# A change to a kernel

A Trainium2 kernel in Tile for eight cores. Each change is traced through the code before it is run; then its result is given, and at the end why.

## The inputs

From the reference program:

~~~python
D_MODEL = 2048
BATCH = 1
SEQ = 256
DEPTH = 1
N_ATTN_HEADS = 8
ATTN_HEAD_DIM = 128
ATTN_WIDTH = N_ATTN_HEADS * ATTN_HEAD_DIM
Q_BLOCK = 128
LRU_WIDTH = D_MODEL // 2
LRU_BLOCKS = 8
LRU_BLOCK = LRU_WIDTH // LRU_BLOCKS
CONV_WIDTH = 4
LRU_C = 8.0
D_FF = ((8 * D_MODEL // 3 + 255) // 256) * 256
N_MOD = 9
EPS = 1e-6
IN_WIDTHS = (ATTN_WIDTH, ATTN_WIDTH, ATTN_WIDTH, LRU_WIDTH, LRU_WIDTH, D_MODEL, D_MODEL)
IN_TOTAL = sum(IN_WIDTHS)
IN_SPLITS = tuple(int(s) for s in np.cumsum(IN_WIDTHS)[:-1])
kernel_name = "hybrid_stickbreak_rglru_macaron_adaln"
_drawn_inputs = setup_float32
def setup_float32(seed: int = 0) -> dict:
    key = jax.random.key(0)
    ks = jax.random.split(key, 24)
    f32 = jnp.float32
    def nrm(k, shape, std):
        return jax.random.normal(k, shape, f32) * std
    u = jax.random.uniform(ks[13], (DEPTH, LRU_WIDTH), f32, 0.9, 0.999)
    a0 = u ** (1.0 / LRU_C)
    lam = jnp.log(a0) - jnp.log1p(-a0)
    return {
        "x": nrm(ks[0], (BATCH, SEQ, D_MODEL), 1.0),
        "c": nrm(ks[1], (BATCH, D_MODEL), 1.0),
        "w_ada": nrm(ks[2], (DEPTH, D_MODEL, N_MOD * D_MODEL), 0.5 * D_MODEL ** -0.5),
        "b_ada": nrm(ks[3], (DEPTH, N_MOD * D_MODEL), 0.01),
        "norm_ffn1": 1.0 + nrm(ks[4], (DEPTH, D_MODEL), 0.01),
        "w_ffn1_in": nrm(ks[5], (DEPTH, D_MODEL, 2 * D_FF), D_MODEL ** -0.5),
        "w_ffn1_out": nrm(ks[6], (DEPTH, D_FF, D_MODEL), D_FF ** -0.5),
        "norm_mix": 1.0 + nrm(ks[7], (DEPTH, D_MODEL), 0.01),
        "w_in": nrm(ks[8], (DEPTH, D_MODEL, IN_TOTAL), D_MODEL ** -0.5),
        "conv_w": nrm(ks[9], (DEPTH, CONV_WIDTH, LRU_WIDTH), CONV_WIDTH ** -0.5),
        "conv_b": nrm(ks[10], (DEPTH, LRU_WIDTH), 0.01),
        "w_rg_gate": nrm(ks[11], (DEPTH, LRU_BLOCKS, LRU_BLOCK, LRU_BLOCK), LRU_BLOCK ** -0.5),
        "b_rg_gate": nrm(ks[12], (DEPTH, LRU_WIDTH), 0.01),
        "w_in_gate": nrm(ks[14], (DEPTH, LRU_BLOCKS, LRU_BLOCK, LRU_BLOCK), LRU_BLOCK ** -0.5),
        "b_in_gate": nrm(ks[15], (DEPTH, LRU_WIDTH), 0.01),
        "lru_lambda": lam,
        "w_branch_attn": nrm(ks[16], (DEPTH, ATTN_WIDTH, D_MODEL), ATTN_WIDTH ** -0.5),
        "w_branch_lru": nrm(ks[17], (DEPTH, LRU_WIDTH, D_MODEL), LRU_WIDTH ** -0.5),
        "w_out": nrm(ks[18], (DEPTH, D_MODEL, D_MODEL), D_MODEL ** -0.5),
        "norm_ffn2": 1.0 + nrm(ks[19], (DEPTH, D_MODEL), 0.01),
        "w_ffn2_in": nrm(ks[20], (DEPTH, D_MODEL, 2 * D_FF), D_MODEL ** -0.5),
        "w_ffn2_out": nrm(ks[21], (DEPTH, D_FF, D_MODEL), D_FF ** -0.5),
        "norm_final": 1.0 + nrm(ks[22], (D_MODEL,), 0.01),
    }
def setup_float32(seed=0):
    import zlib
    import numpy as np
    out = dict(_drawn_inputs(seed))
    spreads = {}
    factors = {'b_ada': 5.525,
     'norm_ffn1': 8.0,
     'norm_mix': 8.0,
     'conv_b': 8.0,
     'w_rg_gate': 2.8,
     'b_rg_gate': 64.0,
     'b_in_gate': 59.212,
     'norm_ffn2': 56.606,
     'norm_final': 31.828}
    for name, (base, spread) in spreads.items():
        noise = np.random.default_rng([zlib.crc32(name.encode()), seed]).standard_normal(out[name].shape)
        drawn = base * np.exp(spread * noise) if base else spread * noise
        out[name] = __import__('jax').numpy.asarray(drawn.astype(out[name].dtype))
    for name, factor in factors.items():
        out[name] = (out[name] * factor).astype(out[name].dtype)
    return out
def setup_inputs():
    return {k: jnp.asarray(v).astype(jnp.bfloat16) for k, v in setup_float32(0).items()}
~~~

## The kernel

This version passes the check below.

~~~python
from concourse import mybir
import concourse.bass as bass
from concourse.masks import make_lower_triangular, make_upper_triangular
F32 = mybir.dt.float32
BF = mybir.dt.bfloat16
U16 = mybir.dt.uint16
ALU = mybir.AluOpType
ACT = mybir.ActivationFunctionType
ET = mybir.EngineType
D = 2048
NT = 256
DFF = 5632
FC = 704
EPS = 1e-6
GROUP = [list(range(8))]
SCALE = 128 ** -0.5
WINDOW = 2.6
def input_shard_spec():
    return {"w_ffn1_out": (None, ("core_a", "core_b", "hbm"), None)}
def kernel(tc, ins, outs):
    nc = tc.nc
    V, S, T, G, SP = nc.vector, nc.scalar, nc.tensor, nc.gpsimd, nc.sync
    pida = S.partition_id()
    pidv = V.partition_id()
    pidg = G.partition_id()
    def slot(eng, v):
        return eng.snap(nc.s_assert_within(v, 0, 7, skip_runtime_bounds_check_because="core index below 8"))
    x_to = [slot(S, ((pida * 2) & 7) + i) for i in range(2)]
    q_to = [slot(S, (pida * 3 + i) & 7) for i in range(3)]
    xr_of = slot(T, T.partition_id() >> 1)
    gr_of = slot(S, (pida >> 1) + 4)
    q_of = slot(V, (pidv * 43) >> 7)
    k_of = slot(V, ((pidv + 8) * 43) >> 7)
    v_of = slot(G, ((pidg + 16) * 43) >> 7)
    wdmas = []
    small = []
    tiles = {}
    stream = []
    state = {"hold": None}
    def issue(out, in_, cost):
        d = SP.dma_start(out=out, in_=in_)
        def after(dep, why):
            tc.add_manual_dep(d.ins, dep.ins.name, mybir.DependencyInfo(mybir.DependencyClass.Sync, mybir.DependencyReason.DATA), reason=why)
        tot = 0
        for dep, c in reversed(wdmas):
            tot += c
            if tot >= WINDOW:
                after(dep, "load window")
                break
        if state["hold"] is not None:
            after(state["hold"], "exchange first")
            state["hold"] = None
        wdmas.append((d, cost))
        if small and len(wdmas) > 24 and len(wdmas) % 3 == 0:
            small.pop(0)()
    def wload(key, alloc, parts):
        def pieces(out, in_):
            n = 2
            for e in in_.shape:
                n *= e
            c = n / 330e3 * (2 if in_.shape[-1] < 256 else 1)
            if c > 0.91:
                h = in_.shape[1] // 2
                ix = (slice(None),) * (len(in_.shape) - 2)
                return pieces(out[(slice(None), slice(0, h)) + ix], in_[(slice(None), slice(0, h)) + ix]) + pieces(
                    out[(slice(None), slice(h, 2 * h)) + ix], in_[(slice(None), slice(h, 2 * h)) + ix])
            return [(out, in_, c)]
        def start():
            tiles[key] = alloc()
            ps = [p for o, i in parts(tiles[key]) for p in pieces(o, i)]
            stream[0:1] = [(key, lambda p=p: issue(*p), p[2]) for p in ps]
        stream.append((key, None, start))
    def step():
        if stream[0][1] is None:
            stream[0][2]()
        key, fn, c = stream.pop(0)
        fn()
        return c
    def feed(us):
        t = 0.0
        while stream and t < us:
            t += step()
    def through(key):
        while any(e[0] == key for e in stream):
            step()
    def hold(ins):
        state["hold"] = ins
    def get(key):
        while any(e[0] == key for e in stream):
            step()
        return tiles[key]
    from contextlib import ExitStack
    with ExitStack() as es:
        pool = es.enter_context(tc.tile_pool(name="sb", bufs=1))
        wp = es.enter_context(tc.tile_pool(name="wp", bufs=1))
        acc = es.enter_context(tc.tile_pool(name="acc", bufs=6, space=bass.MemoryType.PSUM))
        mis = es.enter_context(tc.tile_pool(name="mis", bufs=2, space=bass.MemoryType.PSUM))
        es.enter_context(tc.manual_schedule(engines={ET.PE, ET.SP, ET.Pool, ET.Activation, ET.DVE}))
        def sb(name, shape, dt=F32, tag=None, bufs=1):
            if tag is None:
                return pool.tile(shape, dt, name=name)
            return pool.tile(shape, dt, name=name, tag=tag, bufs=bufs)
        def w8(name, shape):
            return wp.tile(shape, BF, name=name, tag="w8", bufs=4)
        def wslot(name, shape, tag, dt=BF):
            return wp.tile(shape, dt, name=name, tag=tag, bufs={"finA": 4, "finB": 4, "fout": 6, "wa": 6}[tag])
        def pacc(name, shape=(128, 512), dt=F32):
            return acc.tile(list(shape), dt, name=name, tag="acc", bufs=6)
        def pmis(name, shape=(128, 512), dt=F32):
            return mis.tile(list(shape), dt, name=name, tag="mis", bufs=2)
        shg = [sb(f"shg{i}", [128, 8, 2], BF) for i in range(3)]
        ey = [sb(f"ey{t}", [128, 8, 272], BF) for t in range(2)]
        rv = [sb(f"rv{t}", [128, 8, 256], BF) for t in range(2)]
        ya, yl = rv
        em = [sb(f"em{t}", [128, 8, 256], BF) for t in range(2)]
        hx = [sb(f"hx{t}", [128, 8, 256], BF) for t in range(2)]
        hg = rv + em + hx
        stg = [sb(f"stg{i}", [128, 8, 2]) for i in range(3)]
        cc = es.enter_context(tc.collective(
            replica_groups=GROUP,
            shared_outs=[t[:] for t in shg + ey + hg + stg],
            sems=25,
        ))
        semi = iter(range(25))
        pend = []
        def xchg(dst, src, repeat=None, rearrange=None, more=None):
            if more is not None:
                s = pend[0][0] if pend else cc.sems[next(semi)]
                pend.append((s, cc.remote_dma_broadcast_einops(dst, src, remote_sem=s, repeat=repeat), dst))
                if not more:
                    cc.wait_inc(s, sum(p[1] for p in pend), acquire=[p[2] for p in pend])
                    pend.clear()
                return
            s = cc.sems[next(semi)]
            if repeat:
                inc = cc.remote_dma_broadcast_einops(dst, src, remote_sem=s, repeat=repeat)
            else:
                inc = cc.remote_dma_broadcast_einops(dst, src, remote_sem=s, rearrange=rearrange)
            cc.wait_inc(s, inc, acquire=[dst])
        AG = "R p f -> S p R f"
        A2A = "R p S f -> S p R f"
        vcc = sb("vcc", [16, 128], BF)
        SP.dma_start(out=vcc[:], in_=ins["c"][0].rearrange("(k d) -> k d", d=128))
        vb = sb("vb", [20, 128], BF)
        S.dma_start(out=vb[0:18, :], in_=ins["b_ada"][0].rearrange("(m d) -> m d", d=D)[:, bass.ds(pida * 256, 256)].rearrange("m (t d) -> m t d", t=2))
        S.dma_start(out=vb[18:20, :], in_=ins["norm_ffn1"][0][bass.ds(pida * 256, 256)].rearrange("(t d) -> t d", t=2))
        vr = sb("vr", [14, 128], BF)
        def sload(out, in_):
            small.append(lambda: SP.dma_start(out=out, in_=in_))
        wada = ins["w_ada"][0].rearrange("(k p) c -> p k c", p=128)
        def load_ada(m):
            for hf in range(2):
                wload(("ada", m, hf), lambda: wslot(f"ada{m}{hf}", [128, 8, 256], "wa"),
                      lambda t, hf=hf: [(t[:], wada[:, hf * 8:hf * 8 + 8, bass.ds(pid * 256 + m * D, 256)])])
        def load_in(which):
            wi = ins[f"w_{which}_in"][0].rearrange("(k p) c -> p k c", p=128)
            for i in range(4):
                ks = slice(4 * i, 4 * i + 4)
                wload((which, "a", i), lambda i=i: wslot(f"{which}a{i}", [128, 4, 768], "finA"),
                      lambda t, ks=ks: [(t[:, h:h + 2, g * 384:(g + 1) * 384], wi[:, ks.start + h:ks.start + h + 2, bass.ds(pid * FC + g * DFF, 384)]) for h in (0, 2) for g in range(2)])
            for i in range(4):
                ks = slice(4 * i, 4 * i + 4)
                wload((which, "b", i), lambda i=i: wslot(f"{which}b{i}", [128, 4, 640], "finB"),
                      lambda t, ks=ks: [
                          (t[:, :, 0:320], wi[:, ks, bass.ds(pid * FC + 384, 320)]),
                          (t[:, :, 384:640], wi[:, ks, bass.ds(pid * FC + DFF + 384, 256)]),
                          (t[:, :, 320:384], wi[:, ks, bass.ds(pid * FC + DFF + 640, 64)])])
        def in_lhs(which, k, g, j):
            t = get((which, "a" if j < 3 else "b", k // 4))
            c0 = g * 384 + j * 128 if j < 3 else {(0, 3): 0, (0, 4): 128, (2, 5): 256, (1, 3): 384, (1, 4): 512}[(g, j)]
            return t[:, k % 4, c0:c0 + 128]
        xsrc = ins["x"][0].rearrange("(u p) d -> p u d", p=128)
        win = ins["w_in"][0].rearrange("(k p) c -> p k c", p=128)
        wo1 = ins["w_ffn1_out"][0]
        def load_out1(i):
            wload(("ffn1", "o", i), lambda: wslot(f"ffn1o{i}", [128, D], "fout"),
                  lambda t: [(t[:], wo1[i * 128:i * 128 + 128, :])] if i < 5 else [(t[64:128, :], wo1[640:704, :])])
        load_out1(0)
        wload("xo", lambda: sb("xo", [128, 2, 256], BF), lambda t: [(t[:], xsrc[:, :, bass.ds(pid * 256, 256)])])
        load_ada(1)
        load_ada(0)
        load_in("ffn1")
        for i in range(1, 6):
            load_out1(i)
        for m in (2, 4, 3):
            load_ada(m)
        for n in ("r", "i"):
            g = ins["w_rg_gate" if n == "r" else "w_in_gate"]
            wload(("wgt", n), lambda n=n: sb(f"wgt{n}", [128, 128], BF), lambda t, g=g: [(t[:], g[0, bass.ds(pid, 1), :, :].rearrange("o c d -> c (o d)"))])
        for h in range(2):
            wload(("wx", h), lambda h=h: wslot(f"wx{h}", [128, 8, 256], "finB"), lambda t, h=h: [(t[:], win[:, h * 8:h * 8 + 8, bass.ds(pid * 256 + 3072, 256)])])
        for h in range(2):
            wload(("wqkv", h), lambda h=h: wslot(f"wqkv{h}", [128, 8, 384], "finA"), lambda t, h=h: [(t[:], win[:, h * 8:h * 8 + 8, bass.ds(pid * 384, 384)])])
        for i in range(2):
            wload(("wg", i), lambda i=i: w8(f"wg{i}", [128, 16, 256]), lambda t, i=i: [(t[:], win[:, :, bass.ds(pid * 256 + 5120 + i * D, 256)])])
        wload("wb", lambda: w8("wb", [128, 2, 8, 256]),
              lambda t: [(t[:, i, :, :], ins[n][0].rearrange("(k p) c -> p k c", p=128)[:, :, bass.ds(pid * 256, 256)]) for i, n in enumerate(["w_branch_attn", "w_branch_lru"])])
        wload("wo", lambda: w8("wo", [128, 16, 256]), lambda t: [(t[:], ins["w_out"][0].rearrange("(k p) c -> p k c", p=128)[:, :, bass.ds(pid * 256, 256)])])
        for m in (5, 7, 6):
            load_ada(m)
        load_in("ffn2")
        wo2 = ins["w_ffn2_out"][0].rearrange("(r h) d -> h r d", r=8)
        for j in range(6):
            if j == 4:
                load_ada(8)
            p0 = 64 if j == 5 else 0
            wload(("ffn2", "o", j), lambda j=j: wslot(f"ffn2o{j}", [128, 8, 256], "fout"),
                  lambda t, j=j, p0=p0: [(t[p0:128, :, :], wo2[j * 128:j * 128 + 128 - p0, :, bass.ds(pid * 256, 256)])])
        get(("ffn1", "o", 0))
        pid = SP.partition_id()
        for i, n in enumerate(["norm_mix", "norm_ffn2"]):
            sload(vr[2 * i:2 * i + 2, :], ins[n][0][bass.ds(pid * 256, 256)].rearrange("(t d) -> t d", t=2))
        sload(vr[4:6, :], ins["norm_final"][bass.ds(pid * 256, 256)].rearrange("(t d) -> t d", t=2))
        sload(vr[6:10, :], ins["conv_w"][0][:, bass.ds(pid * 128, 128)])
        for i, n in enumerate(["conv_b", "b_rg_gate", "b_in_gate", "lru_lambda"]):
            sload(vr[10 + i:11 + i, :], ins[n][:, bass.ds(pid * 128, 128)])
        xo = get("xo")
        through(("ada", 0, 1))
        feed(1.1)
        ident = sb("ident", [128, 128], BF)
        identf = sb("identf", [128, 128])
        G.memset(identf[:], 1.0)
        G.affine_select(out=identf[:], in_=identf[:], compare_op=ALU.is_equal, fill=0.0, base=0, pattern=[[-1, 128]], channel_multiplier=1)
        ltri = sb("ltri", [128, 128])
        make_lower_triangular(nc, ltri[:], -1.0, diag=True)
        negm = sb("negm", [128, 128], BF)
        make_lower_triangular(nc, negm[:], -1e30, diag=True)
        mhalf = sb("mhalf", [128, 2])
        V.memset(mhalf[:], -0.5)
        onesf = sb("onesf", [128, 128])
        V.memset(onesf[:], 1.0)
        nonesf = sb("nonesf", [128, 128])
        V.memset(nonesf[:], -1.0)
        onesb = sb("onesb", [128, 128], BF)
        V.memset(onesb[:], 1.0)
        V.tensor_copy(ident[:], identf[:])
        wsrc = sb("wsrc", [128, 256], BF)
        V.memset(wsrc[:], 0.0)
        warm = sb("warm", [128, 2])
        S.activation(warm[:], mhalf[:], ACT.Silu)
        pv = pmis("pv", [128, 36], BF)
        T.transpose(pv[:, 0:16], vcc[:], ident[0:16, 0:16])
        vT = sb("vT", [128, 64])
        cf = sb("cf", [128, 16])
        S.activation(cf[:], pv[:, 0:16], ACT.Silu)
        cact = sb("cact", [128, 16, 2], BF)
        V.tensor_copy(cact[:, :, 0], cf[:])
        V.tensor_sub(cact[:, :, 1], cf[:], cact[:, :, 0])
        def bada(m):
            return vT[:, 16 + 2 * m:18 + 2 * m]
        mods = sb("mods", [128, 18])
        fill = []
        def ada_later(m, then=None):
            ps = []
            def one(t, k):
                if not ps:
                    ps.append(pmis(f"pada{m}", [128, 2, 2]))
                T.matmul(ps[0][:, t, :], lhsT=get(("ada", m, k // 8))[:, k % 8, t * 128:(t + 1) * 128], rhs=cact[:, k, :], start=(t == 0 and k == 0), stop=(k == 15), skip_group_check=True)
            def end():
                V.tensor_add(mods[:, 2 * m:2 * m + 2], ps[0][:, :, 0], bada(m))
                V.tensor_add(mods[:, 2 * m:2 * m + 2], ps[0][:, :, 1], mods[:, 2 * m:2 * m + 2])
                if then:
                    then()
            for k in range(16):
                for t in range(2):
                    fill.append(lambda t=t, k=k: one(t, k))
            fill.append(end)
        def tick(n=1):
            for _ in range(n):
                if fill:
                    fill.pop(0)()
        def ada(m):
            ada_later(m)
            tick(33)
        def keep_warm(n, f=0):
            ps = pmis("pwarm", (128, 256))
            for i in range(n):
                T.matmul(ps[:], lhsT=ident[:], rhs=wsrc[:], start=True, stop=True)
                tick(f)
        spot = sb("spot", [128, 8])
        V.memset(spot[:, bass.ds(k_of, 1)], 0.0)
        spot2 = sb("spot2", [128, 8])
        G.memset(spot2[:, bass.ds(v_of, 1)], 0.0)
        sv = sb("sv", [128, 2])
        dg = sb("dg", [128, 2, 2, 128], BF)
        rstd = sb("rstd", [128, 256])
        def expand(cols, out, name):
            for u in range(2):
                V.tensor_scalar(out=dg[:, 0, u, :], in0=identf[:], scalar1=cols[:, u:u + 1], scalar2=None, op0=ALU.mult)
            for u in range(2):
                V.scalar_tensor_tensor(out=dg[:, 1, u, :], in0=identf[:], scalar=cols[:, u:u + 1], in1=dg[:, 0, u, :], op0=ALU.mult, op1=ALU.subtract)
            ps = pmis(name, (128, 256))
            for i in range(2):
                T.matmul(ps[:], lhsT=onesb[:], rhs=dg[:, i, :, :].rearrange("p a b -> p (a b)"), start=(i == 0), stop=(i == 1))
            S.copy(out, ps[:])
        def expand_rstd(name):
            G.tensor_tensor(out=sv[:], in0=sv[:], in1=mhalf[:], op=ALU.pow)
            expand(sv, rstd[:], name)
        zs = [sb(f"zs{t}", [128, 256], BF) for t in range(2)]
        sq = [sb(f"sq{t}", [128, 256], BF) for t in range(2)]
        def finish_h(h, t, ps, gate, base, pm, pst):
            ga, ba = pm
            z = V.scalar_tensor_tensor(out=zs[t][:], in0=ps, scalar=ga[:, t:t + 1], in1=ba[:, t, :], op0=ALU.mult, op1=ALU.add)
            xchg(ey[t][:, :, 0:256], zs[t][:], repeat=AG)
            return z
        def finish_stat(h, t, ps, gate, base, pst):
            V.scalar_tensor_tensor(out=h[:, t, :], in0=ps, scalar=gate[:, t:t + 1], in1=base[:, t, :], op0=ALU.mult, op1=ALU.add)
            stat(h[:, t, :], t, pst)
        def premul(gate, base, a):
            ga = sb(f"ga{len(pre)}", [128, 2])
            V.tensor_mul(ga[:], gate[:], a[:])
            ba = sb(f"ba{len(pre)}", [128, 2, 256], tag="ba", bufs=1)
            for t in range(2):
                V.tensor_scalar(out=ba[:, t, :], in0=base[:, t, :], scalar1=a[:, t:t + 1], scalar2=None, op0=ALU.mult)
            pre.append((ga, ba))
            return ga, ba
        pre = []
        def send_z(h, t, a, pst):
            V.tensor_scalar(out=zs[t][:], in0=h, scalar1=a[:, t:t + 1], scalar2=None, op0=ALU.mult)
            xchg(ey[t][:, :, 0:256], zs[t][:], repeat=AG)
            stat(h, t, pst)
        def stat(h, t, pst):
            S.activation(sq[t][:], h, ACT.Square)
            for u in range(2):
                T.matmul(pst[:, u:u + 1], lhsT=sq[t][:, u * 128:(u + 1) * 128], rhs=onesb[:, 0:1], start=(t == 0 and u == 0), stop=(t == 1), skip_group_check=True)
        def send_stat(pst, i):
            s = sb(f"sts{i}", [128, 2])
            d = V.tensor_scalar(out=s[:], in0=pst[:], scalar1=1.0 / D, scalar2=EPS / 8, op0=ALU.mult, op1=ALU.add)
            xchg(stg[i][:], s[:], repeat=AG)
            return d
        def make_rstd(i):
            V.tensor_reduce(out=sv[:], in_=stg[i][:].rearrange("p r u -> p u r"), axis=mybir.AxisListType.X, op=ALU.add)
            expand_rstd(f"prs{i}")
        def send_shift(i, m):
            s = sb(f"shs{i}", [128, 2], BF)
            d = V.tensor_copy(s[:], mods[:, 2 * m:2 * m + 2])
            xchg(shg[i][:], s[:], repeat=AG)
            return d
        def put_shift(i):
            for t in range(2):
                V.tensor_copy(ey[t][:, :, 256:257], shg[i][:, :, t:t + 1])
        T.transpose(pv[:, 16:36], vb[:], ident[0:20, 0:20])
        V.tensor_copy(vT[:, 16:36], pv[:, 16:36])
        pxo = pmis("pxo", [128, 2, 256], BF)
        for t in range(2):
            for u in range(2):
                T.transpose(pxo[:, t, u * 128:(u + 1) * 128], xo[:, u, t * 128:(t + 1) * 128], ident[:])
        xTo = sb("xTo", [128, 2, 256], BF)
        S.copy(xTo[:], pxo[:])
        ada(1)
        a1 = sb("a1", [128, 2])
        V.scalar_tensor_tensor(out=a1[:], in0=mods[:, 2:4], scalar=1.0, in1=vT[:, 34:36], op0=ALU.add, op1=ALU.mult)
        pst = pacc("pstx", (128, 2))
        for t in range(2):
            send_z(xTo[:, t, :], t, a1, pst)
        send_stat(pst, 0)
        ada_later(0)
        keep_warm(14, 2)
        tick(99)
        hold(send_shift(0, 0))
        keep_warm(10)
        put_shift(0)
        G1 = [(0, 0), (1, 0), (0, 1), (1, 1), (0, 2), (1, 2)]
        G2 = [(0, 3), (1, 3), (0, 4), (1, 4), (2, 5)]
        b2 = sb("b2", [128, 16])
        hid = [sb(f"hid{j}", [128, 256], BF) for j in range(6)]
        sil = [sb(f"sil{j}", [128, 256]) for j in range(3)]
        def in_group(which, tiles, order, mid=None, tail=0):
            pss = [pacc(f"p2{g}{j}", (128, 257)) for g, j in tiles]
            n = len(tiles)
            seq = [(i, a) for i in range(16 - tail) for a in range(n)]
            for p in range(0, n, 2):
                seq += [(i, a) for i in range(16 - tail, 16) for a in range(p, min(n, p + 2))]
            for i, a in seq:
                if mid and i == 13:
                    mid()
                    mid = None
                t, r = order[i]
                g, j = tiles[a]
                T.matmul(pss[a][:], lhsT=in_lhs(which, 2 * r + t, g, j), rhs=ey[t][:, r, 0:257], start=(i == 0), stop=(i == 15), skip_group_check=True)
            return pss
        def evac2(psg, psu, j):
            S.copy(b2[:, 2 * j:2 * j + 1], psg[:, 256:257])
            S.copy(b2[:, 2 * j + 1:2 * j + 2], psu[:, 256:257])
            ug = pool.tile([128, 256], F32, name=f"f2g{j}", tag="unsc", bufs=4)
            V.tensor_mul(ug[:], psg[:, 0:256], rstd[:])
            s = sil[j % 3]
            S.activation(s[:], ug[:], ACT.Silu, bias=b2[:, 2 * j:2 * j + 1])
            uu = pool.tile([128, 256], F32, name=f"f2u{j}", tag="unsc", bufs=4)
            V.tensor_mul(uu[:], psu[:, 0:256], rstd[:])
            V.scalar_tensor_tensor(out=hid[j][:], in0=uu[:], scalar=b2[:, 2 * j + 1:2 * j + 2], in1=s[:], op0=ALU.add, op1=ALU.mult)
        gfb = sb("gfb", [128, 256])
        def small_cols():
            while small:
                small.pop(0)()
            pv2 = pmis("pv2", [128, 14], BF)
            T.transpose(pv2[:], vr[:], ident[0:14, 0:14])
            V.tensor_copy(vT[:, 50:64], pv2[:])
        TR = [(t, r) for t in range(2) for r in range(8)]
        RT = [(t, r) for r in range(8) for t in range(2)]
        def ffn_in(which, mid, order=TR, between=None, sent=None, after=None):
            pss = in_group(which, [(0, 0), (1, 0), (0, 1), (1, 1), (0, 2), (1, 2)], order, mid, tail=4)
            for j in range(3):
                evac2(pss[2 * j], pss[2 * j + 1], j)
                if sent:
                    sent(j)
            if between:
                between()
            tl = [(0, 3), (1, 3), (0, 4), (1, 4), (2, 5)]
            pss = {}
            seq = [(i, a) for i in range(8) for a in (0, 1)] + [(i, a) for i in range(8) for a in (2, 3, 4)]
            seq += [(i, a) for i in range(8, 13) for a in range(5)]
            seq += [(i, a) for g in ((0, 1), (2, 3), (4,)) for i in range(13, 16) for a in g]
            for i, a in seq:
                if a not in pss:
                    pss[a] = pacc(f"p2{tl[a][0]}{tl[a][1]}", (128, 257))
                t, r = order[i]
                T.matmul(pss[a][:], lhsT=in_lhs(which, 2 * r + t, *tl[a]), rhs=ey[t][:, r, 0:257], start=(i == 0), stop=(i == 15), skip_group_check=True)
                if i == 15 and a in (1, 3):
                    j = 3 + a // 2
                    evac2(pss[a - 1], pss[a], j)
                    if sent:
                        sent(j)
                    if after:
                        after(j)
            pm = pss[4]
            S.copy(b2[:, 10:11], pm[:, 256:257])
            um = pool.tile([128, 256], F32, name="f2m", tag="unsc", bufs=4)
            V.tensor_mul(um[:], pm[:, 0:256], rstd[:])
            S.activation(sil[2][64:128, :], um[0:64, :], ACT.Silu, bias=b2[0:64, 10:11])
            V.scalar_tensor_tensor(out=hid[5][64:128, :], in0=um[64:128, :], scalar=b2[64:128, 10:11], in1=sil[2][64:128, :], op0=ALU.add, op1=ALU.mult)
            if sent:
                sent(5)
        ffn_in("ffn1", lambda: make_rstd(0), order=RT, after=lambda j: small_cols() if j == 4 else None)
        cdg = sb("cdg", [128, 4, 128], BF)
        for j in range(4):
            V.tensor_scalar(out=cdg[:, j, :], in0=ident[:], scalar1=vT[:, 56 + j:57 + j], scalar2=None, op0=ALU.mult)
        hb = sb("hb", [128, 2])
        spl = sb("spl", [128, 3])
        V.tensor_scalar(out=hb[:], in0=vT[:, 61:63], scalar1=0.5, scalar2=None, op0=ALU.mult)
        S.activation(spl[:, 0:1], vT[:, 63:64], ACT.Softplus, scale=-1.0)
        V.tensor_scalar(out=spl[:, 1:2], in0=spl[:, 0:1], scalar1=-4.0, scalar2=None, op0=ALU.mult)
        V.tensor_scalar(out=spl[:, 2:3], in0=spl[:, 0:1], scalar1=4.0, scalar2=None, op0=ALU.mult)
        part = em
        def out_dims(t, f=0, at=None):
            pss = {}
            seq = [(q, j2, k) for k in range(4) for q in range(4) for j2 in range(2)] + [(q, j2, k) for q in range(4) for k in (4, 5) for j2 in range(2)] if t == 0 else [(q, j2, k) for q in range(4) for j2 in range(2) for k in range(6)]
            left = {}
            for n, (q, j2, k) in enumerate(seq):
                if at and n in at:
                    at[n]()
                own = t == 1 and q == 3
                b = (q, j2) if own else q
                if b not in pss:
                    pss[b] = pacc(f"po{t}{q}{j2}")
                    left[b] = 6 if own else 12
                o = 0 if own else j2 * 256
                c0 = (2 * (2 * q + j2) + t) * 128
                p0 = 64 if k == 5 else 0
                T.matmul(pss[b][:, o:o + 256], lhsT=get(("ffn1", "o", k))[p0:128, c0:c0 + 128], rhs=hid[k][p0:128, :], start=(k == 0 and o == 0), stop=(k == 5), skip_group_check=True)
                tick(f)
                left[b] -= 1
                if left[b] == 0:
                    if own:
                        d = (S.copy if j2 == 0 else V.tensor_copy)(part[t][:, 2 * q + j2, :], pss[b][:, 0:256])
                    elif q % 2 == 0:
                        S.copy(part[t][:, 2 * q:2 * q + 2, :], pss[b][:])
                    else:
                        d = V.tensor_copy(part[t][:, 2 * q:2 * q + 2, :], pss[b][:])
            xchg(rv[t][:], part[t][:], rearrange=A2A)
            return d
        def rs_sum(t, name):
            ps = pmis(name, (128, 256))
            for r in range(8):
                T.matmul(ps[:], lhsT=ident[:], rhs=rv[t][:, r, :], start=(r == 0), stop=(r == 7))
            return ps
        g1h = sb("g1h", [128, 2])
        a2 = sb("a2", [128, 2])
        pm1 = []
        def after2():
            V.tensor_scalar(out=g1h[:], in0=mods[:, 4:6], scalar1=0.5, scalar2=None, op0=ALU.mult)
        def after4():
            V.scalar_tensor_tensor(out=a2[:], in0=mods[:, 8:10], scalar=1.0, in1=vT[:, 50:52], op0=ALU.add, op1=ALU.mult)
            pm1.append(premul(g1h, xTo, a2))
        d0 = out_dims(0)
        through(("ada", 4, 1))
        feed(1.5)
        hold(d0)
        ada_later(2, after2)
        ada_later(4, after4)
        through(("ada", 3, 1))
        feed(4.6)
        h1 = sb("h1", [128, 2, 256])
        def first_half():
            tick(99)
            ps0 = rs_sum(0, "rs0")
            z0 = finish_h(h1, 0, ps0[:], g1h, xTo, pm1[0], pst)
            hold(z0)
            finish_h1(0, ps0)
        def finish_h1(t, ps):
            V.scalar_tensor_tensor(out=h1[:, t, :], in0=ps[:], scalar=g1h[:, t:t + 1], in1=xTo[:, t, :], op0=ALU.mult, op1=ALU.add)
        ada_later(3, lambda: send_shift(1, 3))
        d1 = out_dims(1, 3, {36: first_half})
        hold(d1)
        through(("wqkv", 1))
        put_shift(1)
        pq = {}
        def mix_mm(key, w, ts, rs=range(8)):
            if key not in pq:
                pq[key] = pacc(f"pq{key}", (128, 257))
            for t in ts:
                for r in rs:
                    T.matmul(pq[key][:], lhsT=w(2 * r + t), rhs=ey[t][:, r, 0:257], start=(t == 0 and r == 0), stop=(t == 1 and r == 7), skip_group_check=True)
        def x_mm(t):
            for i in range(2):
                mix_mm(f"x{i}", lambda k: get(("wx", k // 8))[:, k % 8, i * 128:(i + 1) * 128], (t,))
        def qkv_mm(t, which=range(3), rs=range(8)):
            for i in which:
                mix_mm(f"q{i}", lambda k: get(("wqkv", k // 8))[:, k % 8, i * 128:(i + 1) * 128], (t,), rs)
        def gate_mm(n):
            mix_mm(f"g{n}", lambda k: get(("wg", n // 2))[:, k, (n % 2) * 128:(n % 2) * 128 + 128], (0, 1))
        bq = sb("bq", [128, 16])
        tg = [sb(f"tg{n}", [128, 256], tag="tsig", bufs=4) for n in range(4)]
        def shift_col(key, c, sc=1.0):
            S.mul(bq[:, c:c + 1], pq[key][:, 256:257], sc)
        def unscale(key):
            u = pool.tile([128, 1, 256], F32, name=f"un{key}", tag="unsc", bufs=4)
            V.tensor_mul(u[:, 0, :], pq[key][:, 0:256], rstd[:])
            return u
        def to_slot(key, c, dst, slot):
            u = unscale(key)
            return S.activation(dst[:, bass.ds(slot, 1), :], u[:], ACT.Identity, bias=bq[:, c:c + 1])
        def gate_evac(n):
            shift_col(f"g{n}", 5 + n, 0.5)
            u = unscale(f"g{n}")
            S.activation(tg[n][:], u[:, 0, :], ACT.Tanh, bias=bq[:, 5 + n:6 + n], scale=0.5)
        pst = pacc("pst0", (128, 2))
        stat(h1[:, 0, :], 0, pst)
        x_mm(0)
        ps1 = rs_sum(1, "rs1")
        z1 = finish_h(h1, 1, ps1[:], g1h, xTo, pm1[0], pst)
        finish_h1(1, ps1)
        qkv_mm(0, rs=range(4))
        stat(h1[:, 1, :], 1, pst)
        hold(send_stat(pst, 1))
        qkv_mm(0, rs=range(4, 8))
        S.activation(warm[:], mhalf[:], ACT.Tanh)
        x_mm(1)
        for i in range(2):
            shift_col(f"x{i}", i)
        qkv_mm(1, (0,))
        make_rstd(1)
        for i in range(2):
            dx = to_slot(f"x{i}", i, em[0], x_to[i])
        xchg(hx[0][:], em[0][:], rearrange=A2A)
        feed(5.6)
        hold(dx)
        qkv_mm(1, (1, 2))
        for i in range(3):
            shift_col(f"q{i}", 2 + i)
            dq = to_slot(f"q{i}", 2 + i, em[1], q_to[i])
        xchg(hx[1][:], em[1][:], rearrange=A2A)
        feed(0.8)
        hold(dq)
        feed(4.4)
        gate_mm(0)
        pc = pmis("pc", (128, 1, 256))
        for j in (3, 2, 1, 0):
            T.matmul(pc[:, :, 3 - j:256], lhsT=cdg[:, j, :], rhs=hx[0][:, bass.ds(xr_of, 1), 0:253 + j], start=(j == 3), stop=(j == 0), skip_group_check=True)
        xcb = sb("xcb", [128, 256], BF)
        V.tensor_scalar(out=xcb[:], in0=pc[:, 0, :], scalar1=vT[:, 60:61], scalar2=None, op0=ALU.add)
        xc = sb("xc", [128, 1, 256])
        V.tensor_scalar(out=xc[:], in0=pc[:], scalar1=vT[:, 60:61], scalar2=None, op0=ALU.add)
        gx = sb("gx", [128, 1, 256], tag="tlru", bufs=6)
        S.copy(gx[:], hx[0][:, bass.ds(gr_of, 1), :])
        gx, xc = gx[:, 0, :], xc[:, 0, :]
        g2t = sb("g2t", [128, 256], tag="tlru", bufs=6)
        G.tensor_mul(g2t[:], gx, gx)
        G.tensor_scalar(out=g2t[:], in0=g2t[:], scalar1=0.044715, scalar2=1.0, op0=ALU.mult, op1=ALU.add)
        G.tensor_mul(g2t[:], g2t[:], gx)
        gts = []
        for i in range(2):
            ps = pmis(f"plg{i}", (128, 256))
            T.matmul(ps[:], lhsT=get(("wgt", "ri"[i]))[:], rhs=xcb[:], start=True, stop=True)
            o = sb(f"lg{i}", [128, 256], tag="tlru", bufs=6)
            S.activation(o[:], ps[:], ACT.Tanh, bias=hb[:, i:i + 1], scale=0.5)
            gts.append(o)
        keep_warm(10)
        aa = sb("aa", [128, 256], tag="tlru", bufs=6)
        S.activation(aa[:], gts[0][:], ACT.Exp, scale=spl[:, 1:2], bias=spl[:, 1:2])
        th = sb("th", [128, 256], tag="tlru", bufs=6)
        S.activation(th[:], gts[0][:], ACT.Tanh, scale=spl[:, 2:3], bias=spl[:, 2:3])
        qT = sb("qT", [128, 1, 256], BF)
        kT = sb("kT", [128, 1, 256], BF)
        V.tensor_scalar(out=qT[:], in0=hx[1][:, bass.ds(q_of, 1), :], scalar1=SCALE, scalar2=None, op0=ALU.mult)
        V.tensor_copy(kT[:], hx[1][:, bass.ds(k_of, 1), :])
        vTt = sb("vTt", [128, 1, 256], BF)
        G.tensor_copy(vTt[:], hx[1][:, bass.ds(v_of, 1), :])
        qT, kT = qT[:, 0, :], kT[:, 0, :]
        V.scalar_tensor_tensor(out=xc, in0=gts[1][:], scalar=1.0, in1=xc, op0=ALU.add, op1=ALU.mult)
        t1 = sb("t1", [128, 256], tag="tlru", bufs=6)
        V.tensor_mul(t1[:], aa[:], aa[:])
        V.scalar_tensor_tensor(out=t1[:], in0=t1[:], scalar=1.0, in1=th[:], op0=ALU.add, op1=ALU.mult)
        S.activation(g2t[:], g2t[:], ACT.Tanh, scale=0.7978845608028654)
        S.activation(t1[:], t1[:], ACT.Sqrt)
        pz = pacc("pz", (128, 384))
        T.matmul(pz[:, 0:256], lhsT=kT[:, 0:128], rhs=qT, start=True, stop=False, skip_group_check=True)
        T.matmul(pz[:, 256:384], lhsT=kT[:, 128:256], rhs=qT[:, 128:256], start=False, stop=False, skip_group_check=True)
        T.matmul(pz[:, 0:128], lhsT=ident[:], rhs=negm[:], start=False, stop=False, skip_group_check=True)
        T.matmul(pz[:, 256:384], lhsT=ident[:], rhs=negm[:], start=False, stop=False, skip_group_check=True)
        gate_mm(1)
        spz = sb("spz", [128, 3, 128])
        S.activation(spz[:].rearrange("p a b -> p (a b)"), pz[:], ACT.Softplus)
        S.activation(warm[:], mhalf[:], ACT.Exp)
        V.scalar_tensor_tensor(out=gx, in0=g2t[:], scalar=1.0, in1=gx, op0=ALU.add, op1=ALU.mult)
        V.tensor_mul(xc, xc, t1[:])
        hl = sb("hl", [128, 256], tag="tlru", bufs=6)
        V.tensor_tensor_scan(out=hl[:], data0=aa[:], data1=xc, initial=0.0, op0=ALU.mult, op1=ALU.add)
        ylo = sb("ylo", [128, 256], BF)
        dy = V.scalar_tensor_tensor(out=ylo[:], in0=hl[:], scalar=0.25, in1=gx, op0=ALU.mult, op1=ALU.mult)
        xchg(yl[:], ylo[:], repeat=AG)
        hold(dy)
        feed(2.2)
        pvt = pmis("pvt", [128, 2, 128], BF)
        for b in range(2):
            T.transpose(pvt[:, b, :], vTt[:, 0, b * 128:(b + 1) * 128], ident[:])
        vtok = sb("vtok", [128, 2, 128], BF)
        V.tensor_copy(vtok[:], pvt[:])
        T.matmul(pz[:, 0:256], lhsT=ltri[:], rhs=spz[:, 0:2, :], start=False, stop=False, skip_group_check=True)
        T.matmul(pz[:, 128:256], lhsT=nonesf[:], rhs=spz[:, 2, :], start=False, stop=True, skip_group_check=True)
        T.matmul(pz[:, 256:384], lhsT=ltri[:], rhs=spz[:, 2, :], start=False, stop=True, skip_group_check=True)
        wz = sb("wz", [128, 384], BF)
        S.activation(wz[:], pz[:], ACT.Exp)
        expand(vT[:, 54:56], gfb[:], "pgf")
        gate_mm(2)
        pya = pmis("pya", (128, 256))
        T.matmul(pya[:], lhsT=vtok[:, 0, :], rhs=wz[:, 0:256], start=True, stop=False, skip_group_check=True)
        T.matmul(pya[:, 128:256], lhsT=vtok[:, 1, :], rhs=wz[:, 256:384], start=False, stop=True, skip_group_check=True)
        yao = sb("yao", [128, 256], BF)
        dya = V.tensor_copy(yao[:], pya[:])
        xchg(ya[:], yao[:], repeat=AG)
        hold(dya)
        feed(4.6)
        gate_mm(3)
        for n in (2, 3, 0, 1):
            gate_evac(n)
        mg = [sb(f"mg{t}", [128, 256], BF) for t in range(2)]
        def branch(i, t, src):
            ps = pacc(f"pb{i}{t}", (128, 256))
            for r in range(8):
                T.matmul(ps[:], lhsT=get("wb")[:, i, r, t * 128:(t + 1) * 128], rhs=src[:, r, :], start=(r == 0), stop=(r == 7))
            V.scalar_tensor_tensor(out=tg[2 * i + t][:], in0=tg[2 * i + t][:], scalar=1.0, in1=ps[:], op0=ALU.add, op1=ALU.mult)
        g2h = sb("g2h", [128, 2])
        a3 = sb("a3", [128, 2])
        pm2 = []
        def after5():
            V.tensor_scalar(out=g2h[:], in0=mods[:, 10:12], scalar1=0.5, scalar2=None, op0=ALU.mult)
        def after7():
            V.scalar_tensor_tensor(out=a3[:], in0=mods[:, 14:16], scalar=1.0, in1=vT[:, 52:54], op0=ALU.add, op1=ALU.mult)
        def after57():
            after5()
            after7()
            pm2.append(premul(g2h, h1, a3))
        for t in range(2):
            branch(1, t, yl)
        for t in range(2):
            branch(0, t, ya)
            dm = V.tensor_add(mg[t][:], tg[t][:], tg[2 + t][:])
            xchg(em[t][:], mg[t][:], repeat=AG)
        hold(dm)
        through(("ada", 6, 1))
        feed(1.0)
        ada_later(5)
        ada_later(7, after57)
        keep_warm(6, 11)
        tick(99)
        wo = get("wo")
        pw = [pacc(f"pw{t}", (128, 256)) for t in range(2)]
        def out_mm(t, seq):
            for r, n in seq:
                T.matmul(pw[n][:], lhsT=wo[:, 2 * r + t, n * 128:(n + 1) * 128], rhs=em[t][:, r, 0:256], start=(t == 0 and r == 0), stop=(t == 1 and r == 7), skip_group_check=True)
        out_mm(0, [(r, n) for r in range(8) for n in range(2)])
        out_mm(1, [(r, n) for n in range(2) for r in range(8)])
        h2 = sb("h2", [128, 2, 256])
        for t in range(2):
            dz = finish_h(h2, t, pw[t][:], g2h, h1, pm2[0], None)
        pst = pmis("pst1", (128, 2))
        ada_later(6)
        keep_warm(8, 4)
        tick(99)
        hold(send_shift(2, 6))
        for t in range(2):
            V.scalar_tensor_tensor(out=h2[:, t, :], in0=pw[t][:], scalar=g2h[:, t:t + 1], in1=h1[:, t, :], op0=ALU.mult, op1=ALU.add)
        keep_warm(6)
        stat(h2[:, 0, :], 0, pst)
        keep_warm(2)
        stat(h2[:, 1, :], 1, pst)
        put_shift(2)
        send_stat(pst, 2)
        h2k = sb("h2k", [128, 2, 256])
        ph = pmis("ph", (128, 2, 256))
        for u in range(2):
            for t in range(2):
                T.transpose(ph[:, u, t * 128:(t + 1) * 128], h2[:, t, u * 128:(u + 1) * 128], identf[:])
        S.copy(h2k[:], ph[:])
        def send_hid(j):
            p0 = 64 if j == 5 else 0
            xchg(hg[j][p0:128, :, :], hid[j][p0:128, :], repeat=AG, more=None if j == 3 else j not in (2, 5))
        g3b = sb("g3b", [128, 256], tag="tlru", bufs=6)
        ffn_in("ffn2", lambda: make_rstd(2), order=RT, sent=send_hid)
        pso = [pacc(f"pt{u}", (128, 256)) for u in range(2)]
        seq = [(k, h, u) for u in range(2) for k in range(4) for h in range(2)] + [(k, h, u) for u in range(2) for k in (4, 5) for h in range(2)]
        for k, h, u in seq:
            if (k, h, u) == (4, 0, 0):
                ada(8)
                dgf = sb("dgf", [128, 2, 128], tag="tlru", bufs=6)
                for t in range(2):
                    V.tensor_scalar(out=dgf[:, t, :], in0=identf[:], scalar1=mods[:, 16 + t:17 + t], scalar2=0.5, op0=ALU.mult, op1=ALU.mult)
            if (k, h, u) == (4, 1, 0):
                pg3 = pmis("pg3", (128, 256))
                T.matmul(pg3[:], lhsT=onesf[:], rhs=dgf[:].rearrange("p a b -> p (a b)"), start=True, stop=True)
                S.copy(g3b[:], pg3[:])
            p0 = 64 if k == 5 else 0
            for r in range(4 * h, 4 * h + 4):
                T.matmul(pso[u][:], lhsT=hg[k][p0:128, r, u * 128:(u + 1) * 128], rhs=get(("ffn2", "o", k))[p0:128, r, :], start=(k == 0 and r == 0), stop=(k == 5 and r == 7))
        S.activation(spot[:, 0:1], onesf[:, 0:1], ACT.Sqrt)
        res = [w8(f"res{u}", [128, D]) for u in range(2)]
        ssf = sb("ssf", [128, 2, 10])
        for u in range(2):
            h3 = sb(f"h3{u}", [128, 256], tag="tsig", bufs=4)
            V.tensor_mul(h3[:], pso[u][:], g3b[:])
            V.tensor_add(h3[:], h3[:], h2k[:, u, :])
            fo = sb(f"fo{u}", [128, 264], BF)
            j3 = sb(f"j3{u}", [128, 256], tag="tsig", bufs=4)
            S.activation(j3[:], h3[:], ACT.Square, scale=D ** -0.5, accum_out=fo[:, 256:258].bitcast(F32))
            V.tensor_mul(fo[:, 0:256], h3[:], gfb[:])
            xchg(ey[u][:, :, 0:258].bitcast(U16), fo[:, 0:258].bitcast(U16), repeat=AG)
        for u in range(2):
            V.tensor_scalar(out=ssf[:, u, 2:10], in0=ey[u][:, :, 256:258].bitcast(F32).rearrange("p r o -> p (r o)"), scalar1=EPS / 8, scalar2=0.0, op0=ALU.add, op1=ALU.add, accum_out=ssf[:, u, 0:1])
            S.activation(ssf[:, u, 0:1], ssf[:, u, 0:1], ACT.Sqrt)
            V.reciprocal(ssf[:, u, 1:2], ssf[:, u, 0:1])
            for eng, r0, r1 in ((V, 0, 2), (S, 6, 8), (V, 2, 4), (V, 4, 6)):
                o = res[u][:, r0 * 256:r1 * 256].rearrange("p (r d) -> p r d", r=r1 - r0)
                if eng is not S:
                    eng.tensor_scalar(out=o, in0=ey[u][:, r0:r1, 0:256], scalar1=ssf[:, u, 1:2], scalar2=None, op0=ALU.mult)
                else:
                    S.mul(o, ey[u][:, r0:r1, 0:256], ssf[:, u, 1:2])
            for c0, c1 in ((0, 1024), (1024, 2048)) if u == 0 else ((0, 512), (512, 1024), (1536, 2048), (1024, 1536)):
                SP.dma_start(out=outs[0][0, u * 128:(u + 1) * 128, c0:c1], in_=res[u][:, c0:c1])
~~~

## The check

Each version is built for the chip and then run in the instruction-level simulator with its race detector on. The run must end, and the outputs must be finite and agree with the reference within bounds. A version can fail by a data race, a semaphore race, a deadlock, NaN or inf, wrong values, a read of memory that it has not written, or a refusal by the build. The simulator fills memory that was never written with NaN and refuses most reads of bytes that still belong to an earlier tile. Tile gives a tile its slot at its first write; tiles of one tag take their slots in the order in which the code first writes them, while other ready work may be reordered; a deadlock over slots is found when the kernel is built.

## Change 1, to the kernel above

~~~diff
--- before.py
+++ after.py
@@ -148,8 +148,8 @@
         def sload(out, in_):
             small.append(lambda: SP.dma_start(out=out, in_=in_))
         wada = ins["w_ada"][0].rearrange("(k p) c -> p k c", p=128)
-        def load_ada(m):
-            for hf in range(2):
+        def load_ada(m, hfs=(0, 1)):
+            for hf in hfs:
                 wload(("ada", m, hf), lambda: wslot(f"ada{m}{hf}", [128, 8, 256], "wa"),
                       lambda t, hf=hf: [(t[:], wada[:, hf * 8:hf * 8 + 8, bass.ds(pid * 256 + m * D, 256)])])
         def load_in(which):
@@ -201,8 +201,8 @@
         load_in("ffn2")
         wo2 = ins["w_ffn2_out"][0].rearrange("(r h) d -> h r d", r=8)
         for j in range(6):
-            if j == 4:
-                load_ada(8)
+            if j in (4, 5):
+                load_ada(8, (j - 4,))
             p0 = 64 if j == 5 else 0
             wload(("ffn2", "o", j), lambda j=j: wslot(f"ffn2o{j}", [128, 8, 256], "fout"),
                   lambda t, j=j, p0=p0: [(t[p0:128, :, :], wo2[j * 128:j * 128 + 128 - p0, :, bass.ds(pid * 256, 256)])])
@@ -229,6 +229,8 @@
         V.memset(mhalf[:], -0.5)
         onesf = sb("onesf", [128, 128])
         V.memset(onesf[:], 1.0)
+        halff = sb("halff", [128, 128])
+        V.memset(halff[:], 0.5)
         nonesf = sb("nonesf", [128, 128])
         V.memset(nonesf[:], -1.0)
         onesb = sb("onesb", [128, 128], BF)
@@ -709,16 +711,26 @@
         g3b = sb("g3b", [128, 256], tag="tlru", bufs=6)
         ffn_in("ffn2", lambda: make_rstd(2), order=RT, sent=send_hid)
         pso = [pacc(f"pt{u}", (128, 256)) for u in range(2)]
-        seq = [(k, h, u) for u in range(2) for k in range(4) for h in range(2)] + [(k, h, u) for u in range(2) for k in (4, 5) for h in range(2)]
+        seq = [(k, h, u) for u in range(2) for k in range(4) for h in range(2)] + [(k, h, u) for k in (4,) for h in range(2) for u in range(2)] + [(5, h, u) for u in range(2) for h in range(2)]
+        pa8 = pmis("pada8", [128, 2, 2])
+        dgf = sb("dgf", [128, 2, 128], tag="tlru", bufs=6)
+        def ada8(hf):
+            for t in range(2):
+                for k in range(8 * hf, 8 * hf + 8):
+                    T.matmul(pa8[:, t, :], lhsT=get(("ada", 8, hf))[:, k % 8, t * 128:(t + 1) * 128], rhs=cact[:, k, :], start=(t == 0 and k == 0), stop=(k == 15), skip_group_check=True)
         for k, h, u in seq:
             if (k, h, u) == (4, 0, 0):
-                ada(8)
-                dgf = sb("dgf", [128, 2, 128], tag="tlru", bufs=6)
+                ada8(0)
+            if (k, h, u) == (5, 0, 0):
+                ada8(1)
+                b8 = bada(8)
                 for t in range(2):
-                    V.tensor_scalar(out=dgf[:, t, :], in0=identf[:], scalar1=mods[:, 16 + t:17 + t], scalar2=0.5, op0=ALU.mult, op1=ALU.mult)
-            if (k, h, u) == (4, 1, 0):
+                    V.scalar_tensor_tensor(out=mods[:, 16 + t:17 + t], in0=pa8[:, t, 0:1], scalar=b8[:, t:t + 1], in1=pa8[:, t, 1:2], op0=ALU.add, op1=ALU.add)
+                V.tensor_scalar(out=dgf[:, 0, :], in0=identf[:], scalar1=mods[:, 16:17], scalar2=None, op0=ALU.mult)
+                S.mul(dgf[:, 1, :], identf[:], mods[:, 17:18])
+            if (k, h, u) == (5, 0, 1):
                 pg3 = pmis("pg3", (128, 256))
-                T.matmul(pg3[:], lhsT=onesf[:], rhs=dgf[:].rearrange("p a b -> p (a b)"), start=True, stop=True)
+                T.matmul(pg3[:], lhsT=halff[:], rhs=dgf[:].rearrange("p a b -> p (a b)"), start=True, stop=True)
                 S.copy(g3b[:], pg3[:])
             p0 = 64 if k == 5 else 0
             for r in range(4 * h, 4 * h + 4):
~~~

### Trace

1. Hunks in order.
 - `load_ada` gains `hfs`. It touches only which `("ada", m, hf)` stream entries are queued (tag "wa", 6 slots of 4096 B per partition).
 - The ffn2 loop queues half 0 of ada 8 before `o4` and half 1 before `o5`.
 - New tile `halff`, [128,128] fp32, 512 B per partition.
 - `seq` reorders the k=4 and k=5 trips. `pa8` (tag "mis") and `dgf` (tag "tlru") are named before the loop, and `ada8(hf)` is new.
 - At (4,0,0) half 0 is multiplied. At (5,0,0) come half 1, `mods[:, 16:18]` through `scalar_tensor_tensor`, and `dgf` on two engines. At (5,0,1) come `pg3` with `halff` and the copy to `g3b`.

2. Load stream. The old tail was o3, ada8/0, ada8/1, o4, o5; the new one is o3, ada8/0, o4, ada8/1, o5. Does a closure pick up the wrong `m`? `m` is a parameter of the call, and `hf=hf` is bound by default. `(j - 4,)` gives (0,) and (1,). Both keys exist once, so `get(("ada", 8, hf))` finds them.

3. Could the slots of "wa" lock? The last tiles are ada5, ada7, ada6 (six), then 8/0 and 8/1, which replace 5/0 and 5/1. Those are consumed in `keep_warm(6, 11)`, long before the k=4 trips. The "fout" tiles of ffn2 replace the ffn1 tiles in the same order as before. `get` at (4,0,0) pulls 8/0 and then o4; at (5,0,0) it pulls 8/1 and then o5. This agrees with the stream order, so no load waits on a later matmul.

4. Is there room for `halff`? Bytes per partition, with 32-byte padding.
 - Pool wp: 4·8192 + 4·6144 + 4·5120 + 6·4096 + 6·4096 = 126976.
 - Pool sb, exchange buffers: 96 + 8704 + 24576 + 192 = 33568.
 - Vectors, xo, wgt: 2304. Constants before the change: 3328. mhalf, warm, vT, cf, cact, mods, spots, sv: 640.
 - dg, rstd, zs, sq: 4096. ga, ba: 2112. sts, shs: 192. xTo, a1: 1056.
 - b2, hid, sil, unsc, gfb: 11328. cdg, hb, spl: 1088. g1h, a2, h1: 2112. bq, tsig: 4160.
 - xcb, xc, tlru: 7680. qT, kT, vTt: 1536. spz, ylo, vtok, wz, yao, mg: 4864. g2h, a3, h2, h2k: 4160. fo, ssf: 1184.
 - The sb sum is 85408, so the total is 212384. With `halff` it is 212896. The usable figure in the Trainium skill is about 208 KiB, which is 212992. The fit has 96 B left; that figure is approximate, so this remains a small risk.

5. PSUM slots of "mis" (two). First writes near the end run pst1, pwarm, ph, prs2, pada8, pg3. `pa8` is named early but first written by the matmul at (4,0,0). Its predecessor two places back, `ph`, is released by `S.copy(h2k[:], ph[:])`. `pg3` takes the slot of prs2, released by the copy in `expand`. No third live tile exists, which rules out a cycle. The "acc" tag holds only the two `pt` tiles here.

6. Accumulation in `pa8`. First trip t=0,k=0 has start and clears the bank's bits. For t=1,k=0 there is no start; its columns are clear, so it overwrites. Half 1 adds k=8..15 on both column pairs, and no start comes between. The intervening `pso` matmuls use other banks. Each of the 4 columns receives 16 terms.

7. `pso[u]` order. For u=0: k 0..3 first, then (4,0,0), (4,1,0), then (5,0,0), (5,1,0), with stop at k=5,r=7. u=1 is the same. Start happens once at k=0,r=0. Is `hg[4]` read before its exchange? The `xchg` for j=5 with `more=False` waits for 4 and 5 together, and it stands inside `ffn_in`, before the loop.

8. `dgf` and `g3b`. `dgf` is first written by VectorE at (5,0,0), `g3b` by the ScalarE copy at (5,0,1), the same order of first writes as before. The two halves of `dgf` are disjoint columns, and `S.mul(dgf[:, 1, :], identf[:], mods[:, 17:18])` takes a [P,1] scale, as `S.mul(o, ey..., ssf[:, u, 1:2])` does. `mods[:, 16:18]` is written just above by VectorE, and Tile supplies the wait. `halff` = 0.5 replaces the former `scalar2=0.5`, so the result is 0.5·g3 in fp32. `g3b` is written before `V.tensor_mul(h3[:], pso[u][:], g3b[:])`.

9. Operands of the new VectorE instruction:
 `V.scalar_tensor_tensor(out=mods[...], in0=pa8[:, t, 0:1], scalar=b8[:, t:t + 1], in1=pa8[:, t, 1:2], ...)`.
 `b8` is `vT[:, 32:34]` in SBUF, a pointer scalar, which does not count as a tensor input. `in0` and `in1` are both tensor inputs, and both lie in `pa8`, a PSUM tile. The Trainium skill's PSUM page allows a VectorE instruction at most one tensor input from PSUM; with two, the chip reads the second as zeros without an error. Do the [128,1] shapes save it? The exemption names pointer scalars and the match pairs; `in1` is a tensor stream whatever its width.

10. What the old form did. `end()` used two adds, each with one PSUM input: `ps[0][:, :, 0]` with `bada(m)`, then `ps[0][:, :, 1]` with `mods`. Elsewhere, such as `tensor_mul(h3, pso, g3b)`, the other tensor is in SBUF as well. The fusion is thus the first instruction with two PSUM tensors, and it breaks a hardware operand rule.

11. How would that show? If the build applies the rule, it refuses the instruction. If it lets it through and the second input reads as zero, the lost term is the product with `cact[:, :, 1]`, the bf16 rounding residue of silu(c), about 2^-9 of the main term. That would be a slight error in one gate, probably within the bounds. If the second input is read properly, the values are right. The printed lines do not show the builder's check.

12. Weighing. Loads, slots, accumulation, ordering and the first writes all hold. The space fit is tight but positive. The one definite violation is the VectorE instruction with two PSUM tensor inputs, on every schedule and before any run. The likeliest result is a refusal at build; the remaining chance is that the instruction is accepted and the small residue does not matter.

Verdict before the run: the build refuses it (chance of passing: 35 in 100).

### Result

The version was refused by the build.

~~~text
ValueError: Not enough space for pool "wp" with 124 kb per partition, max_allocated=0 in MemoryType.SB. There was 123.9375 kb per partition left
Pool allocated at kernel.py:116
~~~

## Trying a fix

The message says that pool "wp" asks for 124 kb per partition, with 123.9375 kb left. Its slots give 32768 + 24576 + 20480 + 24576 + 24576 = 126976 B; 126912 B are left, so 64 B are missing. `halff = sb("halff", [128, 128])` adds 512 B to pool "sb"; without it 448 B would be spare. Step 4 counted 96 B of room from an approximate size; 160 B lie outside its sum, likely a reservation not printed. The repair must free at least 64 B. Only the factor 0.5 needs `halff`, and `S.copy(g3b[:], pg3[:])` can apply it while `onesf` serves the matmul. Shrinking a buffer would touch working code. The two PSUM tensor inputs of step 9 are a separate fault, mended too: two adds, one PSUM input each.

~~~diff
--- before.py
+++ after.py
@@ -230,6 +230,4 @@
         onesf = sb("onesf", [128, 128])
         V.memset(onesf[:], 1.0)
-        halff = sb("halff", [128, 128])
-        V.memset(halff[:], 0.5)
         nonesf = sb("nonesf", [128, 128])
         V.memset(nonesf[:], -1.0)
@@ -725,12 +723,12 @@
                 ada8(1)
                 b8 = bada(8)
-                for t in range(2):
-                    V.scalar_tensor_tensor(out=mods[:, 16 + t:17 + t], in0=pa8[:, t, 0:1], scalar=b8[:, t:t + 1], in1=pa8[:, t, 1:2], op0=ALU.add, op1=ALU.add)
+                V.tensor_add(mods[:, 16:18], pa8[:, :, 0], b8)
+                V.tensor_add(mods[:, 16:18], pa8[:, :, 1], mods[:, 16:18])
                 V.tensor_scalar(out=dgf[:, 0, :], in0=identf[:], scalar1=mods[:, 16:17], scalar2=None, op0=ALU.mult)
                 S.mul(dgf[:, 1, :], identf[:], mods[:, 17:18])
             if (k, h, u) == (5, 0, 1):
                 pg3 = pmis("pg3", (128, 256))
-                T.matmul(pg3[:], lhsT=halff[:], rhs=dgf[:].rearrange("p a b -> p (a b)"), start=True, stop=True)
-                S.copy(g3b[:], pg3[:])
+                T.matmul(pg3[:], lhsT=onesf[:], rhs=dgf[:].rearrange("p a b -> p (a b)"), start=True, stop=True)
+                S.mul(g3b[:], pg3[:], 0.5)
             p0 = 64 if k == 5 else 0
             for r in range(4 * h, 4 * h + 4):
~~~

Removing `halff` returns 512 B, so "wp" fits with 448 B spare. `g3b` is still half of the gate, since 0.5 scales the finished sum exactly, and `S.mul` from PSUM with an immediate already occurs in `shift_col`. The two adds repeat the form of `end()`. The remaining risk is a fault that the allocation refusal hid, in the split load order, the slots or the interleaved `pa8` sums; the trace's steps 3, 5 and 6 make it small. Chance of passing: 90 in 100.

The patched version passed the check.

The run confirms that the space freed is enough, and that the split load and the interleaved sums pass. The patched version was not run on a chip. The patch cures the fault for the check and adds no order. It gives up the separate 0.5 matrix and the fused sum for `mods`; no run tested the two adds alone. Another place was `onesf`: with the change, only the Sqrt activation into `spot` still reads it, and `halff` could serve there.

## Why change 1 failed

The rule comes from the message: a pool must fit in what the earlier pools leave. The Trainium skill's SBUF page gives only an approximate usable size. Before the change, the `pg3` matmul read the existing `onesf` and the factor sat in the `dgf` instruction as `scalar2=0.5`, so the gate needed no constant tile of its own and both pools fitted.

On a chip. The build refuses this version, so no program exists and nothing reaches a chip.

The trace in hindsight. The forecast was right by a wrong cause: steps 9 to 12 rested the refusal on two PSUM inputs, while the build stopped at allocation.

Step 4 is false in "The fit has 96 B left". Its sums recount correctly; the limit was taken from an approximate figure. By its sum for "sb" and the message, 85920 + 126912 = 212832 B is available for the two pools.

Step 12 repeats the error in "tight but positive".

The operand fault of step 9 is absent from the patched version, whose two adds each take one tensor input from `pa8`. Whether the builder would have refused the fused instruction was not run.

To carry over. When a change adds a constant tile while a pool total lies within a few hundred bytes of an approximate limit, treat the limit as uncertain by more than the margin, and check whether an older tile such as `onesf` can serve in place of the new one or has lost its use.
